# A change to a kernel

A Trainium2 kernel in raw Bass. Each change is traced through the code before it is run; then its result is given, and at the end why.

## The inputs

From the reference program:

~~~python
D_MODEL = 1024
BATCH = 1
SEQ = 512
DEPTH = 2
GRID_W = 64
CTX_LEN = 256
HEAD_DIM = 64
N_Q_HEADS = 8
N_KV_HEADS = 2
GQA_GROUP = N_Q_HEADS // N_KV_HEADS
ATTN_WIDTH = N_Q_HEADS * HEAD_DIM
KV_WIDTH = N_KV_HEADS * HEAD_DIM
CONV_GROUPS = 4
CONV_WIDTH = CONV_GROUPS * 64
CONV_K = 3
FOURIER_GROUPS = 4
FOURIER_GROUP_DIM = 64
FOURIER_WIDTH = FOURIER_GROUPS * FOURIER_GROUP_DIM
N_BRANCHES = 3
D_FF = 4 * D_MODEL
Q_BLOCK = 128
ROPE_THETA = 10000.0
ROPE_HALF = HEAD_DIM // 2
EPS = 1e-6
N_MOD = 6
OFF_B = 0
OFF_C = OFF_B + CONV_WIDTH
OFF_X = OFF_C + CONV_WIDTH
OFF_F = OFF_X + CONV_WIDTH
OFF_Q = OFF_F + FOURIER_WIDTH
OFF_K = OFF_Q + ATTN_WIDTH
OFF_V = OFF_K + KV_WIDTH
OFF_G = OFF_V + KV_WIDTH
IN_WIDTH = OFF_G + N_BRANCHES * D_MODEL
N_EVEN = (DEPTH + 1) // 2
N_ODD = DEPTH // 2
CONF_WIDTH = D_MODEL // 2
CONF_KERNEL = 31
LRU_WIDTH = D_MODEL // 2
LRU_HEADS = 8
LRU_HEAD_DIM = LRU_WIDTH // LRU_HEADS
LRU_CONV = 4
LRU_C = 8.0
AB_OUT = CONF_WIDTH + LRU_WIDTH
def setup_inputs(seed=0):
    out = dict(first_inputs(seed))
    for name, value in second_inputs(seed + 1).items():
        if name != "x":
            out[name + "_2"] = value
    return out
def setup_inputs(seed=0):
    import zlib
    import numpy as np
    out = dict(_drawn_inputs(seed))
    spreads = {}
    factors = {'ctx': 2.874,
     'g_q': 8.0,
     'g_k': 8.0,
     'conf_ln_b_2': 3.896,
     'lru_b_a_2': 22.341,
     'lru_b_x_2': 8.0}
    for name, (base, spread) in spreads.items():
        noise = np.random.default_rng([zlib.crc32(name.encode()), seed]).standard_normal(out[name].shape)
        drawn = base * np.exp(spread * noise) if base else spread * noise
        out[name] = __import__('jax').numpy.asarray(drawn.astype(out[name].dtype))
    for name, factor in factors.items():
        out[name] = (out[name] * factor).astype(out[name].dtype)
    return out
~~~

## The kernel

This version passes the check below. Parts that the changes do not touch are left out, as marked.

~~~python
from contextlib import ExitStack
import numpy as np
import concourse.bass as bass
from concourse import mybir
F32 = mybir.dt.float32
F32R = mybir.dt.float32r
ALU = mybir.AluOpType
ACT = mybir.ActivationFunctionType
AX_X = mybir.AxisListType.X
P = 128
D = 1024
KB = D // P
SEQ = 512
CTX = 256
DEPTH = 2
HEAD = 64
N_HEADS = 8
N_MOD = 6
FF = 4096
FF2 = 2816
EPS = 1e-6
R = 4
TILE = KB * P
LEAD = 3
FFN_GROUPS = ((0, 8), (8, 8), (16, 6))
FFN_TILES = sum(2 * n + KB for _, n in FFN_GROUPS)
KT_ALL = (SEQ + CTX) // P
Z_B, Z_C, Z_X, Z_F, Z_Q, Z_K = 0, 2, 4, 6, 8, 12
FIRST = 2 * KB
FIRST_IN_RING = {10: 0, 11: 1, 12: 2, 13: 3}
HALF_GROUPS = {(0, "ctx"): (0, 8, 16), (0, "main"): (1, 0, 0), (1, "main"): (1, 0, 0)}
MOD_STEPS = tuple((i, k, s) for i in range(N_MOD) for k in range(KB) for s in range(2 if i < 2 else 1))
MOD_AT = tuple(u for u in range(60) for _ in range(2 if u % 16 == 4 else 1))
MOD_BUFFERS = 3
assert len(MOD_STEPS) == len(MOD_AT)
def mod_last(i, k):
    return max(n for n, (a, b, _) in enumerate(MOD_STEPS) if (a, b) == (i, k))
SHIFT = 96
FRONT = (Z_F, Z_F + 1, Z_K, Z_Q, "dft", Z_Q + 1, "mix", Z_Q + 2, Z_Q + 3,
         Z_C, Z_X, Z_B, Z_C + 1, Z_X + 1, Z_B + 1, Z_K + 1)
HEAD_BLOCKS = (Z_K, Z_Q, Z_Q + 1, Z_Q + 2, Z_Q + 3)
M_ORDER = (6, 7, 0, 1, 2, 3, 4, 5)
CONF_WIDTH = 31
QK_ORDER = (0, 4, 1, 5, 2, 6, 3, 7)
WARM, WARM_MIXED, WARM_POST = (4, 2, 8), (0, 2, 11), (2, 2, 11)
PE_TAPS = tuple(range(1, 17))
DVE_TAPS = (0,) + tuple(range(17, CONF_WIDTH))
# ... lines 48 to 53 stand in the diff
    return 2 if stream == "main" else 1
def fill_tiles(layer, stream):
    of, g0, n = HALF_GROUPS[layer, stream]
    out = []
    for i in range(16):
        out.append(("gate", i))
        for g in range(g0 + n * i // 16, g0 + n * (i + 1) // 16):
            out += [("mod", 2 * g), ("mod", 2 * g + 1)]
        if i % 4 == 3:
            out.append(("branch", i // 4))
    return out
def vector_columns():
    cols, at = {}, 0
    for name, n in (
        ("c", 8), ("c_ctx", 8), ("b_mod0", 48), ("b_mod1", 48),
        ("g1_0", 8), ("g1_1", 8), ("g2_0", 8), ("g2_1", 8),
        ("w_conv0", 6), ("w_conv1", 6), ("gq0", 1), ("gq1", 1), ("gk0", 1), ("gk1", 1),
        ("pre_mix0", 8), ("pre_mix1", 8), ("post_mix0", 8), ("post_mix1", 8),
        ("pre_ffn0", 8), ("pre_ffn1", 8), ("post_ffn0", 8), ("post_ffn1", 8),
        ("ab_b", 16), ("conf_w", 31 * 4), ("conf_b", 4), ("ln_g", 4), ("ln_b", 4),
        ("lru_w", 16), ("lru_b", 4), ("lru_ba", 4), ("lru_bx", 4), ("lru_lam", 4),
        ("ml_b", 16), ("ml_bg", 1), ("head_g", 8),
    ):
        cols[name] = (at, n)
        at += n
    return cols, at
VCOL, N_VCOL = vector_columns()
def plan():
    steps, at = [], 0
    def add(kind, n, layer=0, stream="main"):
        nonlocal at
        steps.append((kind, layer, stream, at))
        at += n
    def block(layer, stream):
        if (layer, stream) == (0, "main"):
            add("norm1", 0, layer, stream)
            add("roots", 0, 1, "ctx")
        add("front", 15 + mix_tiles(stream), layer, stream)
# ... lines 92 to 119 left out
def stream_tiles(w):
# ... lines 121 to 174 left out
    for kind, layer, stream, at in plan()[0]:
# ... lines 176 to 180 left out
        elif kind == "front":
            for block in FRONT:
                if block == "dft":
                    dft()
                elif block == "mix":
                    mix(SEQ if stream == "main" else CTX)
# ... lines 187 to 291 left out
    def now(self, sem, more=0):
        n = self.n.get(id(sem), 0) + more
        if self.i is not None and id(sem) in self.per:
# ... lines 295 to 297 left out
    def next(self, sem, n=1):
# ... lines 299 to 309 left out
def build(nc, ws, vecs, mats, ropes, x_in, ctx_in, bv_in, out, upto=None):
# ... lines 311 to 314 left out
    with ExitStack() as stack:
        def sb(name, shape, dt=F32):
            return stack.enter_context(nc.sbuf_tensor(name, shape, dt))
        def sem(name):
            return stack.enter_context(nc.semaphore(name))
# ... lines 320 to 323 left out
        xc = sb("xc", [P, KB, CTX])
        h_hi = sb("h_hi", [P, KB, SEQ], F32R)
# ... lines 326 to 329 left out
        kv = sb("kv", [P, 12, SEQ], F32R)
# ... lines 331 to 336 left out
        c_wide = scr[:, 1, CTX:].rearrange("p (k c) -> p k c", k=KB)
# ... lines 338 to 345 left out
        ones_r = sb("ones_r", [P, P], F32R)
# ... lines 347 to 356 left out
        ring = stack.enter_context(nc.psum_tensor("ring", [P, R, SEQ], F32))
        ones, ident, head_ones, causal = (mat[:, i * P:(i + 1) * P] for i in range(4))
        kvf = kv[:, :, :].rearrange("p a b -> p (a b)")
        nk = SEQ + CTX
# ... lines 361 to 396 left out
        consts = sem("constants_ready")
        dve_own = sem("vector_own")
# ... lines 399 to 457 left out
        s_h_sq = sem("residual_squares_ready")
        s_h_sum = sem("residual_squares_added")
        s_h_spread = sem("deferred_rstd_spread")
        s_h_rstd = sem("deferred_rstd_ready")
        s_scaled = sem("first_tiles_scaled")
        s_v_first = sem("first_values_ready")
        s_act = sem("activated")
        s_lam = sem("decay_ready")
        s_row = sem("gate_rows_ready")
        s_col = sem("gate_columns_ready")
        s_row_at = [sem(f"row_at_all_partitions{i}") for i in range(2)]
        s_gated = sem("numerator_gated")
        s_diag = sem("diagonal_ready")
        s_thr = sem("threshold_ready")
        s_normed = sem("head_normed")
        s_qk_hi = sem("qk_upper_ready")
        s_prod = sem("weights_ready")
        s_prod_hi = sem("weights_upper_ready")
        s_den = sem("denominator_ready")
        s_den_sq = sem("denominator_squared")
        s_total = sem("head_total_ready")
        s_acc = sem("squares_summed")
        s_rstd = sem("rstd_ready")
        s_rspread = sem("rstd_spread")
        s_first_in = [sem(f"first_mod_weights_loaded{t}") for t in range(FIRST)]
        s_first = sem("first_mod_weights_multiplied")
        s_first_rows = sem("first_mod_rows_copied")
        s_first_cols = sem("first_mod_columns_ready")
        s_xc_sq = sem("ctx_squares_ready")
        s_first_shift = sem("first_shift_ready")
        s_x_sq = sem("x_squares_ready")
        s_x_added = sem("x_squares_added")
        s_x_sum = sem("x_squares_summed")
        s_x_root = sem("x_roots_ready")
        s_mod_cols = sem("mod_columns_ready")
        s_mod_in = [sem(f"mod_weights_loaded{i}") for i in range(MOD_BUFFERS)]
        s_mod_read = sem("mod_weights_used")
# ... lines 495 to 500 stand in the diff
            return SEQ if stream == "main" else CTX
        def x_of(stream):
            return x if stream == "main" else xc
        def first_row(i):
            return ring[:, 2 * i, 0:2 * P]
        def first_rows(i):
            return z[:, 8 + i, 0:2 * P]
        def two_blocks(buf, b):
            return buf[:, b:b + 2, :].rearrange("p a b -> p (a b)")
        def first_tile(t):
            if t < R:
                return raw[:, t, :]
            if t < 2 * R:
                return two_blocks(x, 2 * (t - R))
            if t in FIRST_IN_RING:
                return raw[:, FIRST_IN_RING[t], :]
            return two_blocks(z, {8: 0, 9: 2, 14: 4, 15: 6}[t])
        def first_columns(i):
            return bank[2 + i][:, 0:2 * KB]
        strip_rows = ident.rearrange("p (q c) -> p q c", q=4)[:, :, 0:2]
        bias_rows, bias_columns = scr[0:8, 1, 0:P], bank[2][:, 2 * KB:2 * KB + 8]
        xc_squares = z[:, 12:16, :].rearrange("p a b -> p (a b)")
        x_total = z[:, 0:2, CTX:]
        def x_square(k):
            return x_total if k == 0 else z[:, 2 + 2 * (k % 2):4 + 2 * (k % 2), CTX:]
        def summed(kind, layer, stream):
            return kind in ("roots", "norm2", "post_mix", "post_ffn") or (kind, layer) == ("pre_mix", 0)
        def first_roots(stream):
            return small[:, 56:60] if stream == "main" else small[:, 60:64]
        first_main = first_roots("main")
        CTX_BLOCKS = {**{56 + k: (k,) for k in range(6)}, 62: (6, 7)}
        CTX_LOWS = {**{57 + k: (k,) for k in range(5)}, 62: (5, 6), 63: (7,)}
        def ctx_normed(k):
            return z[:, k // 2 % 2, k % 2 * CTX:(k % 2 + 1) * CTX]
        def ctx_shift(k):
            return mod[:, 1, k:k + 1, 1:2].rearrange("p a b -> p (a b)")
        CTX_K, ctx_k_square = Z_B, z[:, Z_B + 1, :CTX]
# ... lines 538 to 549 left out
        class Fill:
            def __init__(self, layer, stream, first, shares):
# ... lines 552 to 559 left out
                for t, (kind, i) in enumerate(self.tiles):
                    if kind != "mod" or i % 2 == 0:
                        self.job.append(len(self.reader))
                        for _ in range(4 if kind == "branch" else 1):
# ... lines 564 to 575 left out
                total = sum(cost[kind] for kind, _ in self.tiles)
                self.ends, at = [0], 0
                for t, (kind, _) in enumerate(self.tiles):
# ... lines 579 to 586 left out
            def bank(self, job):
                return ring[:, 2 + job % 2, :self.T]
# ... lines 589 to 604 left out
        def fill_bank(h, i):
            job = 1 + 3 * h + (0 if h == 7 else i)
            return bank[2][:, :] if job % 2 else ring[:, 3, :]
        def turned_bank(h):
            return bank[2][:, :] if 3 * h % 2 else ring[:, 3, :]
# ... lines 610 to 659 left out
        def _(sp):
# ... lines 661 to 669 left out
                    sp.dma_start(bias_rows, bv_in.rearrange("o (h p) -> (o h) p", p=P)).then_inc(s_bv, 16)
            for u, t in enumerate(FIRST_IN_RING):
                sp.wait_ge(s_first, t + 1)
                sp.dma_start(raw[:, u, :], ws[FIRST + u]).then_inc(loaded[u], 16)
            sp.dma_start(x[:, :, :], x_in.rearrange("(k p) t -> p k t", p=P)).then_inc(s_in, 16)
            def load(t, at_index, after):
                sp.wait_ge(w_ready, after)
                sp.dma_start(raw[:, t % R, :], at_index).then_inc(loaded[t % R], 16)
            def loads(a, b):
                with sp.Fori(0, (b - a) // R, 1) as i:
                    for u in range(R):
                        sp.wait_ge(w_ready, i * R + (a + u - R + 1))
                        sp.dma_start(raw[:, u, :], ws[bass.ds(i * R + (a + u), 1)].rearrange("o p n -> (o p) n"))\
                            .then_inc(loaded[u], 16)
            def mod_load(tile):
                if tile >= MOD_BUFFERS:
                    sp.wait_ge(s_mod_read, mod_last(*divmod(tile - MOD_BUFFERS, KB)) + 1)
                sp.dma_start(mod_weights(tile), ws[n_tiles + tile]).then_inc(s_mod_in[tile % MOD_BUFFERS], 16)
            mid = -(-ff_main // R) * R
            end = mid + 64
            loads(FIRST + R, mid)
            for t in range(mid, end):
                load(t, ws[t], t - R + 1)
                for tile in range(N_MOD * KB):
                    before = MOD_AT[mod_last(*divmod(tile - MOD_BUFFERS, KB))] if tile >= MOD_BUFFERS else -LEAD - R
                    if t == max(mid, ff_main + before + LEAD + R):
                        mod_load(tile)
            last = n_tiles // R * R
            loads(end, last)
            for t in range(last, n_tiles):
                load(t, ws[t], t - R + 1)
            for k in range(KB):
                if k < POOL_ADDS:
                    sp.wait_ge(s_last_added, k + 1)
                else:
                    sp.wait_ge(s_x, 3 * KB + k - POOL_ADDS + 1)
                sp.dma_start(out[k * P:(k + 1) * P, :], x[:, k, :]).then_inc(s_out, 16)
# ... lines 707 to 712 stand in the diff
        @block.scalar
        def _(act):
            C = Counts()
            def split(c, off=0):
                t = c + LEAD
                if isinstance(off, int) and t >= n_tiles:
                    return
                act.wait_ge(loaded[t % R], off * (16 // R) + 16 * ((t - FIRST) // R + 1))
                act.wait_ge(tile_done, off + (t + 1))
                nc.scalar.activation(w_hi[:, t % R, :], raw[:, t % R, :], ACT.Copy).then_inc(w_hi_ready, 1)
            def done(c, off=0):
                act.wait_ge(tile_done, off + (c + 1 + R))
            def begun(at_tile):
                act.wait_ge(post, at_tile + R)
            def squares(src, n, T, residual=False):
                for k in range(n):
                    if residual:
                        act.wait_ge(s_x, C.next(s_x))
                    if k >= 2:
                        act.wait_ge(ss_ready, C.next(ss_ready))
                    nc.scalar.activation(scr[:, k % 2, :T], src(k), ACT.Square).then_inc(sq_ready, 1)
                act.wait_ge(ss_ready, C.next(ss_ready, min(n, 2)))
            def root(ps, T, count):
                nc.scalar.activation(scr[:, 2, :T], ps[:, :T], ACT.Sqrt, bias=eps[:, 0:1], scale=1.0 / count)\
                    .then_inc(root_ready, 1)
            def upper(n, src, dst, bias=None, then=None):
                for k in range(n):
                    if then:
                        then(k)
                    act.wait_ge(t_ready, C.next(t_ready))
                    if bias is None:
                        nc.scalar.activation(dst(k), src(k), ACT.Copy).then_inc(hi_ready, 1)
                    else:
                        nc.scalar.activation(dst(k), src(k), ACT.Identity, bias=bias(k)).then_inc(hi_ready, 1)
            def column_roots(T, cols=root_cols):
                n = T // P
                nc.scalar.activation(cols[:, 0:n].rearrange("p (a b) -> p a b", b=1), banks[:, 0:n, 0:1], ACT.Sqrt,
# ... lines 750 to 752 left out
            def gain_norm(first, is_summed):
# ... lines 754 to 759 left out
                upper(KB, lambda k: scr[:, k % 4, :], lambda k: h_hi[:, k, :])
# ... lines 761 to 767 left out
            def biased(c, off, o, func, column):
                nc.scalar.activation(o, ring[:, c % R, :], func, bias=column).then_inc(evac, 1)
# ... lines 770 to 772 left out
            def ab(first):
                def tile(n, o, func, bias, scale=1.0):
# ... lines 775 to 777 left out
                    nc.scalar.activation(o, ring[:, c % R, :], func, bias=bias, scale=scale).then_inc(post, 1)
# ... lines 779 to 876 left out
            def mix_out(layer, first):
                for u in range(KB):
# ... lines 879 to 886 left out
                    nc.scalar.activation(square_at(u, 0, KB - 1), ring[:, c % R, :], ACT.Square).then_inc(s_mix_sq, 1)
                    nc.scalar.activation(z[:, u, :], ring[:, c % R, :], ACT.Copy).then_inc(evac, 1)
            def residual_parts(i, first, gain):
                begun(first)
                for k in range(KB):
                    act.wait_ge(s_x, C.next(s_x))
                    nc.scalar.activation(h_hi[:, k, :], x[:, k, :], ACT.Copy, scale=v(gain, k)).then_inc(hi_ready, 1)
# ... lines 894 to 896 left out
                for u in range(4):
# ... lines 898 to 900 left out
                    nc.scalar.activation(first_raw(u), ring[:, c % R, :], ACT.Copy).then_inc(post, 1)
# ... lines 902 to 923 left out
            def query_key_parts(h, first=0, last=4):
# ... lines 925 to 927 left out
                parts = ((kv[s, b, :], q, 1.0), (kv[other, b, :], q, 1.0),
                         (kv[s, b + 2, :], k, HEAD ** -0.5), (kv[0:HEAD, b + 3, :], k, HEAD ** -0.5))
# ... lines 930 to 947 left out
            def ml_in(first):
# ... lines 949 to 966 left out
                def parts(k):
                    upper(1, lambda _: renormed(k), lambda _: y_hi[:, k, :])
# ... lines 969 to 1003 left out
            def step(ins):
                ins.then_inc(act_own, 1)
                act.wait_ge(act_own, C.next(act_own))
            def mlstm(first):
                prod0 = C.now(s_prod)
                def upper_part(n):
# ... lines 1010 to 1014 left out
                    nc.scalar.activation(kv[:, 8 + 2 * (k % 2), j], scr[:, 2 + k % 2, j], ACT.Copy).then_inc(s_prod_hi, 1)
                def numerator_square(h):
# ... lines 1017 to 1019 left out
                    nc.scalar.activation(xv[:, h % 2, :], ring[:, 2, :], ACT.Square).then_inc(s_on, 1)
# ... lines 1021 to 1024 left out
                def v_upper(h):
                    act.wait_ge(s_turned, C.next(s_turned))
                    nc.scalar.activation(v_parts(h_hi, h), turned_bank(h).rearrange("p (t d) -> p t d", d=P), ACT.Copy)\
# ... lines 1028 to 1089 left out
            def norm(layer, stream, first, part):
# ... lines 1091 to 1101 left out
                upper(KB, lambda k: scr[:, k % 4, :T], lambda k: h_hi[:, k, :T],
                      lambda k: mod[:, layer, part * KB + k, s:s + 1],
                      first_splits if (layer, stream, part) == (0, "ctx", 0) else None)
            def first_mod(first):
# ... lines 1106 to 1110 left out
                for k in range(KB):
                    nc.scalar.activation(xc_squares[:, k * CTX:(k + 1) * CTX], xc[:, k, :], ACT.Square).then_inc(s_xc_sq, 1)
                root_table()
                act.wait_ge(ss_ready, C.next(ss_ready))
                column_roots(CTX, first_roots("ctx"))
# ... lines 1116 to 1133 left out
            def head_tile(layer, stream, c, n, ss0):
# ... lines 1135 to 1140 left out
                nc.scalar.activation(scr[:, (2, 3, 1, 2, 3)[n], :T], ring[:, c % R, :T], ACT.Square).then_inc(sq_ready, 1)
                nc.scalar.activation(z[:, b, :T], ring[:, c % R, :T], ACT.Copy, scale=g).then_inc(evac, 1)
# ... lines 1143 to 1159 left out
            def front(layer, stream, first):
                T, nf = length(stream), mix_tiles(stream)
                def z_tile(c, block):
                    split(c)
                    done(c)
                    nc.scalar.activation(z[:, block, :T], ring[:, c % R, :T], ACT.Copy).then_inc(evac, 1)
# ... lines 1166 to 1202 left out
            def attention(layer, stream, first):
                T, main = length(stream), stream == "main"
                fl, (pro, per) = fill_of(layer, stream, first), shares(stream)
                n_kt, nq = (KT_ALL, 4) if main else (CTX // P, 2)
# ... lines 1207 to 1302 left out
            def merge(layer, stream, first):
                T = length(stream)
                def gate(m):
# ... lines 1306 to 1308 left out
                    nc.scalar.activation(attn_gate(m)[:, :T], ring[:, c % R, :T], ACT.Tanh, scale=0.5).then_inc(evac, 1)
# ... lines 1310 to 1317 left out
                for j in range(4):
                    split(first + KB + j)
                    for m in (2 * j, 2 * j + 1):
                        act.wait_ge(t_ready, C.next(t_ready))
                        nc.scalar.activation(h_hi[:, m, :T], z[:, m, :T], ACT.Copy, scale=0.5).then_inc(hi_ready, 1)
            def ff(layer, stream, first):
                T = length(stream)
                def body(c, u, off):
# ... lines 1326 to 1330 left out
                    nc.scalar.activation(scr[:, u % 2, :T], ring[:, c % R, :T], ACT.Relu).then_inc(evac, 1)
# ... lines 1332 to 1334 left out
                for u in range(64):
                    body(first + u, u, 0)
                    for k in CTX_BLOCKS.get(u, ()):
                        if k == 0:
                            done(first + 55)
                        upper(1, lambda _: ctx_normed(k), lambda _: h_hi[:, k, :CTX], lambda _: ctx_shift(k))
            def kv_norm1(first):
# ... lines 1342 to 1346 left out
                nc.scalar.activation(ctx_k_square, ring[:, first % R, :CTX], ACT.Square).then_inc(sq_ready, 1)
                nc.scalar.activation(z[:, CTX_K, :CTX], ring[:, first % R, :CTX], ACT.Copy, scale=v("gk1")).then_inc(evac, 1)
                norm(1, "main", first, 0)
                done(first + 1)
                nc.scalar.activation(z[:, 13, :CTX], ring[:, (first + 1) % R, :CTX], ACT.Copy).then_inc(evac, 1)
                split(first + 1)
            def kv_tail():
                head_roots(0, CTX, C.now(ss_ready))
# ... lines 1355 to 1358 left out
            act.wait_ge(consts, 1)
# ... lines 1360 to 1405 left out
        def _(pe):
# ... lines 1407 to 1416 left out
            def product(c, T, a_hi, a_lo, blocks=range(KB), o=None, last=True, first_k=0, before=None):
                o = ring[:, c % R, :T] if o is None else o
# ... lines 1419 to 1424 left out
            def abreast(c, n, T, k0, off=0):
                for k in range(KB):
                    if k0 is not None:
                        pe.wait_ge(lo_ready, k0 + k + 1)
                    for u in range(n):
                        if k == 0:
                            ready(c + u, off)
                        m = three(ring[:, (c + u) % R, :T], *w(c + u, k), h_hi[:, k, :T], h_lo[:, k, :T], k == 0, k == KB - 1)
                        if k == KB - 1:
                            m.then_inc(tile_done, 1)
            def sums(n, T, lhs, ps):
                for k in range(n):
                    pe.wait_ge(sq_ready, C.next(sq_ready))
                    nc.tensor.matmul(ps(k)[:, :T], lhs, scr[:, k % 2, :T], start=(k == 0), stop=(k == n - 1))\
                        .then_inc(ss_ready, 1)
            def keep_warm(first, n):
                pe.wait_ge(post, first + 2)
                for _ in range(n):
                    nc.tensor.matmul(ring[:, (first + 1) % R, :], ones_r[:, :], kv[:, 11, :], start=True, stop=True)
            def column_norm(first, T, squares_before, spread, with_x):
                part_sums(T, 2, squares_before, True, False)
                keep_warm(first, WARM[0])
                part_sums(T, 3, 1, False, True).then_inc(ss_ready, 1)
                keep_warm(first, WARM[1])
                C.next(root_ready)
                spread_rstd(T, spread)
                if with_x:
                    x_spread()
                keep_warm(first, WARM[2] // 2 if with_x else WARM[2])
            def x_spread():
                pe.wait_ge(s_x_rstd, 1)
                for tt in range(SEQ // P):
                    m = nc.tensor.matmul(bank[3][:, tt * P:(tt + 1) * P], first_main[:, tt:tt + 1].to_broadcast([P, P]),
                                         ident, start=True, stop=True)
                m.then_inc(s_x_spread, 1)
            def part_sums(T, at_block, after, start, stop):
                pe.wait_ge(s_acc, C.next(s_acc, after))
                for tt in range(T // P):
                    m = nc.tensor.matmul(bank[tt][:, 0:1], scr[:, at_block, tt * P:(tt + 1) * P], ones[:, 0:1],
                                         start=start, stop=stop)
                return m
            def spread_rstd(T, spread):
                pe.wait_ge(s_rstd, C.next(s_rstd))
                for tt in range(T // P):
                    m = nc.tensor.matmul(spread[:, tt * P:(tt + 1) * P], rstd_cols[:, tt:tt + 1].to_broadcast([P, P]),
                                         ident, start=True, stop=True)
                m.then_inc(s_rspread, 1)
# ... lines 1472 to 1477 stand in the diff
                        m = nc.tensor.matmul(first_columns(i)[:, c * KB:(c + 1) * KB], first_rows(i)[:, c * P:(c + 1) * P],
                                             strip_rows, start=True, stop=True)
                    m.then_inc(s_first_cols, 1)
                pe.wait_ge(s_silu, 1)
                for t in range(FIRST):
                    i, k = 1 - t // KB, t % KB
                    pe.wait_ge(s_first_in[t], 16)
                    for q in range(4):
                        m = nc.tensor.matmul(first_row(i)[32 * q:32 * q + 32, :], c_wide[:, k, :],
                                             first_tile(t)[:, q * 2 * P:(q + 1) * 2 * P], start=k == 0, stop=k == KB - 1)
                    m.then_inc(s_first, 1)
                    if t == KB:
                        pe.wait_ge(s_mat, 16)
                        pe.wait_ge(consts, 2)
                        columns(1)
                    if t == KB + 4:
                        pe.wait_ge(s_bv, 16)
                        part_sums(CTX, 0, 1, True, True).then_inc(ss_ready, 1)
                        C.next(root_ready)
# ... lines 1497 to 1503 stand in the diff
                for tt in range(4):
                    m = nc.tensor.matmul(bank[3][:, tt:tt + 1], x_total[:, tt // 2, tt % 2 * P:(tt % 2 + 1) * P],
                                         ones[:, 0:1], start=True, stop=True)
                m.then_inc(s_x_sum, 1)
            def v_turned(stream, at_post):
                T = length(stream)
                pe.wait_ge(post, at_post)
                for tt in range(T // P):
                    s = slice(tt * P, (tt + 1) * P)
                    m = nc.tensor.matmul(bank[3][:, s], z[:, 13, s], ident, start=True, stop=True)
                m.then_inc(s_turned, 1)
            def head_sums(n, T):
                pe.wait_ge(sq_ready, C.next(sq_ready))
                for tt in range(T // P):
                    m = nc.tensor.matmul(bank[0][:, 8 * n + 2 * tt:8 * n + 2 * tt + 2],
                                         scr[:, (2, 3, 1, 2, 3)[n], tt * P:(tt + 1) * P], head_ones[:, 0:P:HEAD],
                                         start=True, stop=True)
                m.then_inc(ss_ready, 1)
                C.next(root_ready)
            def head_spread(n, T, qn0):
                pe.wait_ge(s_head_rows, C.next(s_head_rows))
                if n >= 2:
                    pe.wait_ge(s_qn, qn0 + n - 1)
                for tt in range(T // P):
                    t = slice(tt * P, (tt + 1) * P)
                    m = nc.tensor.matmul(bank[1 + n % 2][:, t], scr[:, 0, t], ident, start=True, stop=True)
                m.then_inc(s_rspread, 1)
            def kv_norm1(first):
                k0 = C.now(lo_ready)
                C.next(lo_ready, KB)
                ready(first)
                product(first, CTX, h_hi, h_lo, before=blocks_ready(k0))
                part_sums(SEQ, 2, FF_SQUARES, True, False)
                part_sums(SEQ, 3, 1, False, True).then_inc(ss_ready, 1)
                C.next(root_ready)
                ready(first + 1)
                product(first + 1, CTX, h_hi, h_lo)
                spread_rstd(SEQ, bank[0])
            def kv_tail(first):
                pe.wait_ge(sq_ready, C.next(sq_ready))
                for tt in range(CTX // P):
# ... lines 1545 to 1550 left out
            def front(layer, stream, first):
# ... lines 1552 to 1554 left out
                def z_tile(c, before=None):
                    ready(c)
                    product(c, T, h_hi, h_lo, before=before)
# ... lines 1558 to 1561 left out
                if layer:
                    head_spread(0, CTX, 0)
# ... lines 1564 to 1615 left out
                product(c + 8, T, h_hi, h_lo, o=bank[2][:, :T])
            def attention(layer, stream, first):
# ... lines 1618 to 1634 left out
                def fill(i):
                    for t, k in fl.share(i):
# ... lines 1637 to 1639 left out
                        if kind == "gate":
                            if k == 0:
                                bank_free(job)
                            m = three(fl.bank(job), *w(c, k), h_hi[:, k, :T], h_lo[:, k, :T], k == 0, k == 7)
# ... lines 1644 to 1670 left out
                def scores(h, qt):
# ... lines 1672 to 1679 left out
                    for a in range(0, n_k, SEQ):
                        e = min(a + SEQ, n_k)
                        o = ring[:, step_banks * slot + a // SEQ, 0:e - a]
# ... lines 1683 to 1768 left out
            def merge(stream, first):
                T = length(stream)
                for m in range(KB):
                    ready(first + m)
                    product(first + m, T, h_hi, h_lo)
# ... lines 1774 to 1777 left out
                for j in range(4):
                    c = first + KB + j
                    ready(c)
                    for i, o in enumerate((ring[:, c % R, :T], bank[j][:, :T])):
# ... lines 1782 to 1784 left out
            def w_o(T, first):
                k0 = C.now(lo_ready)
                C.next(lo_ready, KB)
                def body(c, u, off):
                    ready(c, off)
                    product(c, T, h_hi, h_lo, before=blocks_ready(k0) if u == 0 else None)
                grouped(pe, KB, first, body, C)
            def ff(layer, stream, first):
# ... lines 1793 to 1796 left out
                def body(c, u, off):
# ... lines 1798 to 1802 left out
                    if u % 16 < KB:
                        product(c, T, h_hi, h_lo)
# ... lines 1805 to 1809 left out
                if (layer, stream) == (0, "main"):
                    for u in range(64):
# ... lines 1812 to 1814 left out
                        if u == 52:
                            spread_rstd(CTX, bank[0])
                else:
                    grouped(pe, 64, first, body, C, size=16)
            def mod_sum(i):
                pe.wait_ge(s_mod_read, mod_last(i, KB - 1) + 1)
                for j in range(KB):
                    for s in range(2 if i < 2 else 1):
                        m = nc.tensor.matmul(mod_sums(i)[:, j, s:s + 1], mod_products(i, s)[:, j * P:(j + 1) * P],
                                             ones[:, 0:1], start=True, stop=True)
# ... lines 1825 to 1832 left out
            def ab(first):
                k0 = C.now(lo_ready)
                C.next(lo_ready, KB)
                def tile(n):
                    ready(first + n)
                    product(first + n, SEQ, h_hi, h_lo)
# ... lines 1839 to 1865 left out
                def mean(b):
                    pe.wait_ge(s_conv, C.next(s_conv))
                    m = nc.tensor.matmul(bank[0][:, :], ones, z[:, 4 + b, :], start=b == 0, stop=b == 3)
                    if b == 3:
                        m.then_inc(s_mean, 1)
                def mixed(n, blocks):
                    c = first + AB_TILES + n
                    for k in blocks:
                        if k < 4:
                            pe.wait_ge(s_conf_lo, k + 1)
                        m = three(ring[:, c % R, :], *w(c, k), y_hi[:, k, :], y_lo[:, k, :], k == 4, k == 3)
# ... lines 1877 to 1886 left out
                for b in range(4):
                    pe.wait_ge(s_ln_sq, b + 1)
                    for tt in range(4):
                        m = nc.tensor.matmul(bank[1][:, 4 * b + tt:4 * b + tt + 1], scr[:, b, tt * P:(tt + 1) * P],
                                             ones[:, 0:1], start=True, stop=True)
# ... lines 1892 to 1916 left out
            def mixed_norm(layer, first):
                for part in range(2):
# ... lines 1919 to 1922 left out
                    for tt in range(4):
                        m = nc.tensor.matmul(bank[tt][:, 0:1], scr[:, 2 + part, tt * P:(tt + 1) * P], ones[:, 0:1],
# ... lines 1925 to 1930 left out
            def four_abreast(first):
                k0 = C.now(lo_ready)
                C.next(lo_ready, KB)
                def block(u, k):
                    c = first + u
                    m = three(ring[:, c % R, :], *w(c, k), h_hi[:, k, :], h_lo[:, k, :], k == 0, k == KB - 1)
# ... lines 1937 to 1954 left out
            def ml_in(first):
# ... lines 1956 to 1958 left out
                for u in range(4, 10):
                    ready(first + u)
                    product(first + u, SEQ, h_hi, h_lo)
# ... lines 1962 to 1969 left out
            def ffn(layer, first):
                four_abreast(first)
                for u in range(4, FFN_TILES):
# ... lines 1973 to 1975 left out
                    if pos < 2 * n:
                        product(c, SEQ, h_hi, h_lo)
# ... lines 1978 to 1987 left out
            def mlstm(first):
# ... lines 1989 to 2015 left out
                def score_t(h, n):
# ... lines 2017 to 2023 left out
                    keys, o = slice(n * P, (n + 1) * P), ring[:, k % 2, n * P:]
                    nc.tensor.matmul(o, kv[:, b + 2, keys], kv[:, b, n * P:], start=True, stop=False)
                    nc.tensor.matmul(o, kv[:, b + 3, keys], kv[:, b + 1, n * P:], start=False, stop=True)\
                        .then_inc(s_st, 1)
                def values(h, n):
# ... lines 2029 to 2040 left out
                    three(ring[:, 2, j], h_hi[:, vb, vc], h_lo[:, vb, vc], kv[:, b, j], kv[:, b + 1, j], n == 0, n == 3)
                    nc.tensor.matmul(bank[3][0:32, j], ones_r[:, 0:32], kv[:, b, j], start=n == 0, stop=False)
                    nc.tensor.matmul(bank[3][0:32, j], ones_r[:, 0:32], kv[:, b + 1, j], start=False, stop=n == 3)\
                        .then_inc(s_pv, 1)
                def total(h):
                    pe.wait_ge(s_den_sq, h + 1)
                    for tt in range(4):
                        m = nc.tensor.matmul(bank[1][:, 4 * h + tt:4 * h + tt + 1],
                                             xv[:, h % 2, tt * P:(tt + 1) * P], ones[:, 0:1], start=True, stop=True)
# ... lines 2050 to 2104 left out
                for k in range(KB):
# ... lines 2106 to 2111 left out
                    for u in range(2):
                        m = three(ring[:, (c + u) % R, :], *w(c + u, k), y_hi[:, k, :], y_lo[:, k, :], k == 0, k == KB - 1)
# ... lines 2114 to 2118 left out
            for kind, layer, stream, first in steps:
# ... lines 2120 to 2128 left out
                elif kind == "post_ffn":
                    last_norm(first, ring[:, 0, :] if layer else bank[0])
# ... lines 2131 to 2159 left out
        def _(dve):
            C = Counts()
            def step(ins, sem=dve_own):
                ins.then_inc(sem, 1)
                dve.wait_ge(sem, C.next(sem))
# ... lines 2165 to 2221 left out
            def normed_parts(T, src, gain_of, shift_of=None, kept=None, shift_made=None):
# ... lines 2223 to 2226 left out
                for k in range(KB + lag):
# ... lines 2228 to 2237 left out
                    if k >= lag:
                        n = k - lag
                        dve.wait_ge(hi_ready, C.next(hi_ready))
                        nc.vector.scalar_tensor_tensor(h_lo[:, n, :T], scr[:, n % 4, :T], shift_of(n) if shift_of else 0.0,
                                                       f(h_hi[:, n, :T]), ALU.add, ALU.subtract).then_inc(lo_ready, 1)
# ... lines 2243 to 2254 left out
            def xc_square_sum():
                dve.wait_ge(s_xc_sq, KB)
                n = 2 * SEQ
                while n >= CTX:
                    o = scr[:, 0, :CTX] if n == CTX else xc_squares[:, 0:n]
# ... lines 2260 to 2280 left out
            def gains(layer, half, conditions=2):
                sc, g = (3 * half + 1) * KB, VCOL[f"g{half + 1}_{layer}"][0]
# ... lines 2283 to 2327 left out
            def kv_tail():
                head_rstds(0, CTX)
                v_lower("ctx")
                head_normed(0, CTX, False, CTX_K)
# ... lines 2332 to 2410 left out
            def attention(layer, stream, first):
# ... lines 2412 to 2414 left out
                n_kt = KT_ALL if main else CTX // P
# ... lines 2416 to 2445 left out
                def maxima(h, qt):
# ... lines 2447 to 2449 left out
                    view = ring[:, step_banks * slot:step_banks * (slot + 1), :].rearrange("p a b -> p (a b)")
# ... lines 2451 to 2521 left out
            def merge(stream, first):
# ... lines 2523 to 2527 left out
                def sum_of(m, at_tile):
# ... lines 2529 to 2532 left out
                    g, ps = attn_gate(m)[:, :T], bank[m // 2] if m % 2 else ring[:, at_tile % R, :]
                    step(nc.vector.scalar_tensor_tensor(g, g, 1.0, ps[:, :T], ALU.add, ALU.mult))
                    issue(nc.vector.tensor_tensor(z[:, m, :T], z[:, m, :T], g, ALU.add), t_ready)
                def low(m):
                    dve.wait_ge(hi_ready, C.next(hi_ready))
                    issue(nc.vector.scalar_tensor_tensor(h_lo[:, m, :T], z[:, m, :T], 0.5, f(h_hi[:, m, :T]), ALU.mult,
# ... lines 2539 to 2556 left out
            def residual(c, m, off, m_off, layer, stream, part):
# ... lines 2558 to 2563 left out
                step(nc.vector.scalar_tensor_tensor(o, ring[:, c % R, :T], g, o, ALU.mult, ALU.add), post)
# ... lines 2565 to 2574 left out
            def ff(layer, stream, first):
                T = length(stream)
                def mod_step(u):
# ... lines 2578 to 2593 left out
                    if u == 50:
                        dve.wait_ge(root_ready, C.now(root_ready))
                        nc.vector.reciprocal(rstd_cols[:, :CTX // P], first_roots("ctx")[:, :CTX // P]).then_inc(s_rstd, 1)
# ... lines 2597 to 2605 left out
                def ctx_block(k):
                    if k >= 4:
                        dve.wait_ge(lo_ready, C.now(lo_ready))
                    issue(nc.vector.scalar_tensor_tensor(ctx_normed(k), xc[:, k, :], gain[:, 1, 0, 1, k:k + 1],
                                                         bank[0][:, :CTX], ALU.mult, ALU.mult), t_ready)
                def ctx_low(k):
                    dve.wait_ge(hi_ready, C.next(hi_ready))
                    issue(nc.vector.scalar_tensor_tensor(h_lo[:, k, :CTX], ctx_normed(k), ctx_shift(k), f(h_hi[:, k, :CTX]),
# ... lines 2614 to 2646 left out
            def post_norm(gain_of):
                column_rstd(SEQ)
                for k in range(KB):
                    nc.vector.scalar_tensor_tensor(z[:, k, :], z[:, k, :], gain_of(k), ring[:, 0, :],
# ... lines 2651 to 2836 left out
            def residual_parts(i, first, mixed, gain):
                column_rstd(SEQ, between=lambda: lower_w(first))
                for k in range(KB + 2):
# ... lines 2840 to 2842 left out
                    if 1 <= k <= KB:
                        dve.wait_ge(hi_ready, C.next(hi_ready))
                        nc.vector.scalar_tensor_tensor(h_lo[:, k - 1, :], x[:, k - 1, :], v(gain, k - 1),
                                                       f(h_hi[:, k - 1, :]), ALU.mult, ALU.subtract).then_inc(lo_ready, 1)
# ... lines 2847 to 2860 left out
            def ffn(layer, first):
# ... lines 2862 to 2884 left out
                for u in range(4, FFN_TILES):
# ... lines 2886 to 2893 left out
                    o = ring[:, c % R, :]
# ... lines 2895 to 2898 left out
                    elif u < 24:
                        step(nc.vector.tensor_copy(z[:, m, :], o), post)
                        if not layer and m < 4:
                            step(nc.vector.memset(f(kv[HEAD:P, (1, 3, 5, 7)[m], :]), 0.0))
# ... lines 2903 to 2908 left out
            def query_key_parts(h):
# ... lines 2910 to 2912 left out
                issue(nc.vector.tensor_tensor(kv[0:HEAD, b + 1, :], z[s, h // 2, :], f(kv[s, b, :]), ALU.subtract), s_q)
                issue(nc.vector.scalar_tensor_tensor(kv[other, b + 2, :], z[s, 4 + h // 2, :], HEAD ** -0.5,
                                                     f(kv[s, b + 2, :]), ALU.mult, ALU.subtract), s_q)
# ... lines 2916 to 2922 left out
            def ml_in(first):
# ... lines 2924 to 2936 left out
                def scaled(u):
                    done(first + u)
                    issue(nc.vector.tensor_tensor(projected(u), ring[:, (first + u) % R, :], h_rstd, ALU.mult), post)
# ... lines 2940 to 2992 left out
            def mlstm(first):
                prod0 = C.now(s_prod)
                def weights(h, n):
# ... lines 2996 to 3001 left out
                    issue(nc.vector.tensor_tensor(scr[:, 2 + k % 2, j], ring[:, k % 2, j], scr[:, n % 2, j], ALU.mult),
                          s_prod)
                def lower_part(h, n):
# ... lines 3005 to 3007 left out
                    issue(nc.vector.tensor_tensor(kv[:, b + 1, j], scr[:, 2 + k % 2, j], f(kv[:, b, j]), ALU.subtract), s_p)
                def numerator(h):
# ... lines 3010 to 3016 left out
                    issue(nc.vector.scalar_tensor_tensor(head_out(h), z[:, 8 + h, :], 1.0, ring[:, 2, :],
# ... lines 3018 to 3022 left out
                def v_lower(h):
                    dve.wait_ge(hi_ready, C.next(hi_ready))
                    issue(nc.vector.tensor_tensor(v_parts(h_lo, h), turned_bank(h).rearrange("p (t d) -> p t d", d=P),
                                                  f(v_parts(h_hi, h)), ALU.subtract), s_fill_read)
# ... lines 3027 to 3074 left out
                    if n < N_HEADS:
                        normed(n)
                    dve.wait_ge(hi_ready, C.next(hi_ready))
                    issue(nc.vector.tensor_tensor(y_lo[:, n - 1, :], head_out(n - 1), f(y_hi[:, n - 1, :]),
                                                  ALU.subtract), lo_ready)
                    if n == 3:
                        rstds(N_HEADS - 2, N_HEADS)
            dve.sem_inc(post, FIRST + R)
            C.next(post, FIRST + R)
            dve.sem_inc(w_ready, FIRST)
            step(nc.vector.memset(c_wide[:, :, :], 0.0))
            step(nc.vector.memset(eps[:, :], EPS), consts)
            step(nc.vector.memset(f(k_one[HEAD:SHIFT, :, :]), 0.0))
            step(nc.vector.memset(f(k_one[SHIFT:SHIFT + 1, :, :]), 1.0))
            step(nc.vector.memset(f(v_hi[:, :, :, HEAD:P]), 1.0))
            step(nc.vector.memset(f(v_lo[:, :, :, HEAD:P]), 0.0))
            dve.wait_ge(s_silu, 2)
            c_in = c_act[:, :].rearrange("p (s k) -> p k s", s=2)
            both(c_in, c_parts[:, :, 0:2], c_parts[:, :, 2:4])
            dve.wait_ge(s_vec, 16)
            dve.wait_ge(s_lam, 1)
            lam = vec[:, VCOL["lru_lam"][0]:VCOL["lru_lam"][0] + 4]
            e_, r_, q_, a_ = (small[:, i:i + 4] for i in (4, 8, 12, 16))
            step(nc.vector.tensor_scalar(r_, e_, 2.0, None, ALU.add))
            step(nc.vector.reciprocal(r_, r_))
            step(nc.vector.tensor_tensor(r_, r_, e_, ALU.mult))
            step(nc.vector.tensor_tensor(q_, r_, r_, ALU.mult))
            step(nc.vector.tensor_scalar(a_, q_, 1.0 / 17, 1.0 / 15, ALU.mult, ALU.add))
            for odd in (13, 11, 9, 7, 5, 3, 1):
                step(nc.vector.tensor_tensor(a_, a_, q_, ALU.mult))
                step(nc.vector.tensor_scalar(a_, a_, 1.0 / odd, None, ALU.add))
            step(nc.vector.scalar_tensor_tensor(a_, a_, 2.0, r_, ALU.mult, ALU.mult))
            step(nc.vector.tensor_scalar(r_, lam, -1.0, 0.0, ALU.mult, ALU.max))
            step(nc.vector.tensor_tensor(a_, a_, r_, ALU.add))
            step(nc.vector.tensor_scalar(decay[:, :], a_, -8.0, None, ALU.mult))
            step(nc.vector.tensor_scalar(o_bias[:, :], vec[:, VCOL["ml_b"][0] + 8:VCOL["ml_b"][0] + 16], 0.5, None, ALU.mult))
            for o, name, n in ((half_b, "ab_b", 8), (half_ba, "lru_ba", 4), (half_bx, "lru_bx", 4)):
                step(nc.vector.tensor_scalar(o[:, :], vec[:, VCOL[name][0]:VCOL[name][0] + n], 0.5, None, ALU.mult))
# ... lines 3113 to 3119 stand in the diff
                                             ident[:, 32 * g:32 * g + 1].to_broadcast([P, HEAD]),
                                             ident[:, HEAD + 32 * g:HEAD + 32 * g + 1].to_broadcast([P, HEAD]), ALU.add))
            for kind, layer, stream, first in steps:
                if kind == "mod":
                    xc_square_sum()
                    first_added(1)
                    gains(0, 0)
                elif kind == "norm1" and (layer, stream) == (0, "ctx"):
                    dve.wait_ge(root_ready, C.next(root_ready))
                    norm(0, "ctx", 0)
                    step(nc.vector.tensor_copy(v_bias[:, :], bias_columns))
                elif kind == "roots":
                    C.next(root_ready)
                elif kind == "norm1":
                    norm(layer, stream, 0)
                elif kind == "norm2":
                    if stream == "ctx":
                        dve.wait_ge(s_x_root, 1)
                        nc.vector.reciprocal(first_main, first_main).then_inc(s_x_rstd, 1)
                    norm(layer, stream, 3)
                elif kind == "front":
                    front(layer, stream, first)
                elif kind == "kv_norm1":
                    kv_norm1(first)
                elif kind == "attn":
                    attention(layer, stream, first)
                elif kind == "merge":
                    merge(stream, first)
                elif kind == "w_o":
                    w_o(layer, stream, first)
                elif kind == "pre_mix":
                    normed_parts(SEQ, x, lambda k: v(f"pre_mix{layer}", k))
                elif kind == "post_ffn" and layer:
                    post_norm(lambda k: v(f"post_ffn{layer}", k))
                elif kind == "ab":
                    ab(first)
                elif kind == "mix_out":
                    mix_out(layer, first)
# ... lines 3158 to 3183 left out
~~~

## The check

Each version is built for the chip and then run in the instruction-level simulator with its race detector on. The run must end, and the outputs must be finite and agree with the reference within bounds. A version can fail by a data race, a semaphore race, a deadlock, NaN or inf, wrong values, a read of memory that it has not written, or a refusal by the build. The simulator fills memory that was never written with NaN and refuses most reads of bytes that still belong to an earlier tile.

## Change 1, to the kernel above

~~~diff
--- before.py
+++ after.py
@@ -48,6 +48,7 @@
 PAD = 16
 POOL_ADDS = 5
 FF_SQUARES = 7
+FIRST_WARM = (1, 1, 1, 2, 6)
 AB_GATE_TILE = (5, 7, 10, 12)
 AB_LRU, AB_GELU, AB_TAPS, AB_TILES = 8, 13, 17, 25
 def mix_tiles(stream):
@@ -495,6 +496,7 @@
         s_chunk_sum = sem("mod_products_summed")
         s_last_scaled = sem("last_output_normed")
         s_last_added = sem("last_output_added_by_pool")
+        s_warm = sem("warm_operand_ready")
         s_out = sem("stored")
         block = stack.enter_context(nc.Block())
         def length(stream):
@@ -707,6 +709,7 @@
             sp.wait_ge(s_out, 16 * KB)
         @block.gpsimd
         def _(pool):
+            nc.gpsimd.memset(h_hi[:, 6:8, CTX:].bitcast(F32), 1.0).then_inc(s_warm, 1)
             for k in range(POOL_ADDS):
                 pool.wait_ge(s_last_scaled, k + 1)
                 nc.gpsimd.tensor_tensor(x[:, k, :], x[:, k, :], z[:, k, :], ALU.add).then_inc(s_last_added, 1)
@@ -1472,6 +1475,12 @@
             def blocks_ready(k0):
                 return lambda k: pe.wait_ge(lo_ready, k0 + k + 1)
             def first_mod():
+                def first_warm(n):
+                    pe.wait_ge(s_warm, 1)
+                    pe.wait_ge(consts, 3)
+                    for _ in range(n):
+                        nc.tensor.matmul(ring[:, 3, :].rearrange("p (a t) -> p a t", a=2), ones_r[:, :], h_hi[:, 6:8, CTX:],
+                                         start=True, stop=True)
                 def columns(i):
                     pe.wait_ge(s_first_rows, 2 - i)
                     for c in range(2):
@@ -1497,7 +1506,10 @@
                         nc.tensor.matmul(bias_columns, bias_rows, ident[0:8, 0:8], start=True, stop=True)
                     if t == KB + 5:
                         spread_rstd(CTX, bank[0])
+                    if t >= KB + 4:
+                        first_warm(FIRST_WARM[t - KB - 4])
                 columns(0)
+                first_warm(FIRST_WARM[4])
                 pe.wait_ge(lo_ready, C.next(lo_ready))
             def x_sums():
                 pe.wait_ge(s_x_added, KB)
@@ -3113,7 +3125,7 @@
             step(nc.vector.tensor_scalar(half_decay[:, :], decay[:, :], 0.5, None, ALU.mult))
             dve.wait_ge(s_mat, 16)
             step(nc.vector.tensor_tensor(pair[:, :], ident[0:4, 0:2], ident[0:4, 2:4], ALU.add), consts)
-            step(nc.vector.tensor_copy(ones_r[:, :], ones))
+            step(nc.vector.tensor_copy(ones_r[:, :], ones), consts)
             step(nc.vector.tensor_copy(ident_r[:, :], ident))
             for g in range(2):
                 step(nc.vector.tensor_tensor(head_pick[:, g * HEAD:(g + 1) * HEAD],
~~~

### Trace

1. The diff, hunk by hunk.
- `FIRST_WARM = (1, 1, 1, 2, 6)`: five repeat counts.
- `s_warm`: one new semaphore.
- Pool queue: a memset of `h_hi[:, 6:8, CTX:]` to 1.0 through an F32 view, incrementing `s_warm`.
- PE `first_mod`: a helper `first_warm(n)` that waits `s_warm` 1 and `consts` 3, then writes `ring[:, 3, :]` from `ones_r` and `h_hi[:, 6:8, CTX:]`.
- PE loop: calls for t >= KB + 4, and one call after `columns(0)`.
- DVE prologue: the `ones_r` copy now increments `consts` in place of `dve_own`.

2. Indices. KB = 8 and FIRST = 16, so the calls in the loop come at t = 12, 13, 14, 15 with index 0, 1, 2, 3, giving 1, 1, 1 and 2 matmuls. The call after `columns(0)` uses index 4, giving 6. The tuple has five entries, so no index runs out; there are 11 added matmuls in all.

3. The `consts` count. DVE's printed increments run in this order: `step(nc.vector.memset(eps[:, :], EPS), consts)` makes 1, the `pair` step makes 2, the `ones_r` copy makes 3. `step` does `ins.then_inc(sem, 1)` and then `dve.wait_ge(sem, C.next(sem))`, so each increment is waited for on DVE before the next instruction. Could PE's waits at 2 and 3 be met by a different increment? All three come from one queue with a wait between each, so value 3 can only mean that the copy is complete. ACT's `act.wait_ge(consts, 1)` and PE's `pe.wait_ge(consts, 2)` at t = 8 keep their meaning, since the added increment comes after both.

4. The lost `dve_own` increment. `step` calls `C.next(dve_own)` only when it uses that semaphore, so the following `ident_r` step asks for one less, matching one increment less. The visible waits on `dve_own` are DVE's through `step`. Old readers of `ones_r`, such as `keep_warm`, rely on later DVE increments; DVE has waited for the copy before making them, so that ordering survives.

5. Can the new PE waits hang? At t = 12 PE waits `s_warm` 1. The memset is the first instruction on the Pool queue and waits for nothing; Pool's first wait, `s_last_scaled`, comes after it. For `consts` 3, DVE must pass `s_silu`, `s_vec`, `s_lam` and `s_mat`. PE has already required `consts` 2 at t = 8, which lies past all of those, and the `ones_r` copy follows `pair` directly. No PE signal stands between 2 and 3. SP's reloads wait `s_first` t + 1 for t = 10..13; at t = 12, `m.then_inc(s_first, 1)` is issued before `first_warm`, so those loads cannot be part of a cycle either.

6. Operand legality. The memset goes to SBUF, which GpSimd may write; the Trainium skill's PSUM page bars it from PSUM only. `h_hi` is `[P, KB, SEQ]` F32R, so 6:8 by 256: gives 128 x 2 x 256, partition dimension first. Writing an F32R tensor through an F32 view is also how `memset(f(k_one...), 1.0)` works, and 1.0 is exact in a reduced format. The matmul has a 128 x 128 F32R stationary operand and 2 x 256 = 512 moving columns. The output `ring[:, 3, :]` viewed as `p a t` is 512 fp32, which is 2048 bytes, exactly one bank. Both operands are F32R.

7. Are both operands written in full before the read? `s_warm` gates all 512 elements per partition, and `consts` 3 gates `ones_r`. No NaN from unwritten memory reaches this matmul.

8. Who else holds the upper half of `h_hi` blocks 6 and 7 in this phase? The early weight tiles lie in `raw`, in `x` through `two_blocks(x, ...)`, and in `z`. `c_wide` and `bias_rows` are in `scr`, and `xc_squares` is `z[:, 12:16]`. The ctx norm writes `h_hi[:, k, :T]` with T = 256, thus columns 0..255, while the memset covers 256..511. Those ranges are disjoint, so even ACT's first ctx parts cannot race with the six trailing matmuls. SP's earliest loads at lines 661 to 669 are not shown; no printed view points them at `h_hi`.

9. The next writer of columns 256..511 is a main-stream norm, `lambda k: h_hi[:, k, :T]` with T = 512. The plan puts the ctx phase first. ACT's ctx front does `done(c)` on `tile_done`, which PE increments on matmuls issued after the warm ones. The TensorE page says matmuls complete in program order, so those reads are over when ACT passes that wait. Pool's write is ordered too, through PE's wait on `s_warm`.

10. PSUM bank of `ring[:, 3]`. `first_row(i)` is `ring[:, 2 * i, 0:2 * P]`: ring 0 for i = 0 and ring 2 for i = 1. `first_columns(i)` is `bank[2]` or `bank[3]`, `bias_columns` is in `bank[2]`, and the ctx root sums and `spread_rstd(CTX, bank[0])` stay in `bank`. `ring` takes four banks as its own tensor. Nothing printed reads ring 3 while the first modulation runs; ACT lines 1106 to 1110 and 1116 to 1133 are left out.

11. Does a warm matmul with `start=True` damage an open group? From t = 8 on, i = 0 and the group accumulates in ring 0 over k = 0..7. The warm matmuls at k = 4..7 clear written-bits over one bank only, ring 3, per the skill's zero-region rule. Ring 0's bits stay, so k = 5..7 still accumulate.

12. Leftover data in ring 3. The first real tile there is `first + 3` of the ctx front, on the same engine, and its first matmul starts a new group. Readers wait `tile_done`. The 256 columns beyond T hold 128.0 and are not read with `:T` slices.

13. Weighing. Riskiest is the new use of `h_hi[:, 6:8, CTX:]`, written by Pool with no wait and read by PE. It closes on `pe.wait_ge(s_warm, 1)` ahead, and on the ctx norm's `h_hi[:, k, :T]` with T = 256 plus ACT's `done(c)` behind. The counts agree, the bank is idle and no wait forms a cycle. What remains is an unseen user of ring 3 or of those columns in the omitted lines. The forecast is a pass.

Verdict before the run: it passes the check (chance of passing: 89 in 100).

### Result

The version passed the check. It also gave the right result on a Trainium2 chip.

## Why change 1 passed

A near version failed with a data race:

~~~text
RaceCondition: Single-core race (core 0)
WRITE(kv) without proper synchronization with prior op WRITE(kv) which is Pool instruction #5, but this WRITE is only synchronized with Pool instructions through #4.
Prior Instruction I-423 :  PL Memset out=[dt.float32@kv_set+5632:[[6144, 128], [1, 512]]] mode=Const constant=1065353216  update:S[warm_operand_ready]++1
Current Instruction I-19488 : DVE Memset wait:S[vector_own]>=4 out=[dt.float32@kv_set+4672:[[6144, 128], [128, 12], [1, 64]]] mode=Const constant=0  update:S[vector_own]++1
~~~

From that version to this one:

~~~diff
--- before.py
+++ after.py
@@ -710,5 +710,5 @@
         @block.gpsimd
         def _(pool):
-            nc.gpsimd.memset(kv[:, 11, :].bitcast(F32), 1.0).then_inc(s_warm, 1)
+            nc.gpsimd.memset(h_hi[:, 6:8, CTX:].bitcast(F32), 1.0).then_inc(s_warm, 1)
             for k in range(POOL_ADDS):
                 pool.wait_ge(s_last_scaled, k + 1)
@@ -1480,5 +1480,6 @@
                     pe.wait_ge(consts, 3)
                     for _ in range(n):
-                        nc.tensor.matmul(ring[:, 3, :], ones_r[:, :], kv[:, 11, :], start=True, stop=True)
+                        nc.tensor.matmul(ring[:, 3, :].rearrange("p (a t) -> p a t", a=2), ones_r[:, :], h_hi[:, 6:8, CTX:],
+                                         start=True, stop=True)
                 def columns(i):
                     pe.wait_ge(s_first_rows, 2 - i)
~~~

The memset is the first instruction in the Pool block and waits for nothing, so every other writer of the buffer must be ordered after it, here through PE's wait for it. `h_hi[:, 6:8, CTX:]` meets that in the printed code. The ctx norm writes `h_hi[:, k, :T]` with T = 256, which is columns 0 to 255. Full-width writers come later, behind PE work that follows `pe.wait_ge(s_warm, 1)`.

The near version wrote `kv[:, 11, :]`, elements 5632 to 6143 of `kv_set`. The message's DVE memset starts at 4672 and writes 12 runs of 64 at step 128, ending at 6143; its last four runs lie in block 11. Its constant 0 and its wait `S[vector_own]>=4` match `step(nc.vector.memset(f(v_lo[:, :, :, HEAD:P]), 0.0))`: four earlier steps use `dve_own`. That memset waits only on DVE's own semaphore; `s_warm` is waited for by PE alone. Had Pool landed last, the part of `v_lo`'s padding that lies in block 11 (four of its twelve runs) would hold 1.0 (not run). The rule, that two writers of the same bytes need an ordering between them, comes from the message.

The trace in hindsight. The forecast was right. Step 8 decided it, by looking for other holders of the chosen bytes; steps 9 and 13 close the later writers through PE. Step 5's reason is false: "so those loads cannot be part of a cycle" is argued from t = 12 alone. The reload for key 13 waits `s_first` 14, which PE makes only after the warm matmul of t = 12. No cycle exists because that warm call waits only for Pool's first instruction and for DVE's `consts` 3, which need no such load. Steps 8, 9, 10 and 12 rest partly on left-out lines: SP's first loads, the start of the plan and parts of ACT. The pass and the chip result settle their doubts about a hidden user of ring 3 or of these columns.

To carry over. When a warm-up operand is filled by an engine that waits for nothing, list every other writer of those bytes, including start-up memsets made through views with other names, and find the wait that orders each one. A wait by the reader alone does not order a second writer.
